# A change to a kernel

A Trainium2 kernel in raw Bass. Each change is traced through the code before it is run; then its result is given, and at the end why.

## The inputs

From the reference program:

~~~python
D_MODEL = 1024
BATCH = 1
SEQ = 1024
DEPTH = 1
DEC_BATCH = 1
DEC_SEQ = 64
PAST_LEN = 512
CHUNK = 64
D_LRU = 512
N_LRU_HEADS = 8
LRU_HEAD_DIM = D_LRU // N_LRU_HEADS
CONV_WIDTH = 4
LRU_C = 8.0
D_S5 = 512
S5_GROUP = 16
N_S5_GROUPS = D_S5 // S5_GROUP
S5_STATE = 64
D_MIX = D_LRU + D_S5
D_IN = 2 * D_LRU + D_S5
PEER_HEADS = 8
PEER_NKEYS = 128
PEER_EXPERTS = PEER_NKEYS * PEER_NKEYS
PEER_DQ = 256
PEER_TOPK = 16
PEER_BLOCK = 256
EPS = 1e-6
kernel_name = "hybrid_rglru_s5_peer_stream_step"
~~~

The reference program's inputs, by name, type and shape:

~~~text
x_prompt: float32 [1, 1024, 1024]
x_sample: float32 [1, 64, 1024]
cache_conv: float32 [1, 1, 3, 512]
state_lru: float32 [1, 1, 512]
state_s5_re: float32 [1, 1, 32, 64]
state_s5_im: float32 [1, 1, 32, 64]
c_prompt: float32 [1, 1024]
c_sample: float32 [1, 1024]
w_ada: float32 [1, 1024, 6144]
b_ada: float32 [1, 6144]
norm1: float32 [1, 1024]
norm2: float32 [1, 1024]
w_in: float32 [1, 1024, 1536]
conv_w: float32 [1, 4, 512]
conv_b: float32 [1, 512]
lru_wa: float32 [1, 8, 64, 64]
lru_ba: float32 [1, 512]
lru_wx: float32 [1, 8, 64, 64]
lru_bx: float32 [1, 512]
lru_lam: float32 [1, 512]
s5_a_re: float32 [1, 32, 64]
s5_a_im: float32 [1, 32, 64]
s5_log_dt: float32 [1, 32]
s5_b_re: float32 [1, 32, 64, 16]
s5_b_im: float32 [1, 32, 64, 16]
s5_c_re: float32 [1, 32, 16, 64]
s5_c_im: float32 [1, 32, 16, 64]
s5_d: float32 [1, 512]
s5_w_glu: float32 [1, 512, 512]
s5_b_glu: float32 [1, 512]
gn_lru: float32 [1, 512]
gn_s5: float32 [1, 512]
w_out: float32 [1, 1024, 1024]
peer_wq: float32 [1, 1024, 2048]
peer_keys: float32 [1, 8, 2, 128, 128]
peer_u: float32 [1, 16384, 1024]
peer_v: float32 [1, 16384, 1024]
norm_f: float32 [1024]
~~~

## The kernel

This version passes the check below. Parts that the changes do not touch are left out, as marked.

~~~python
from contextlib import ExitStack
import concourse.bass as bass
from concourse import mybir
F32 = mybir.dt.float32
F32R = mybir.dt.float32r
U32 = mybir.dt.uint32
ALU = mybir.AluOpType
ACT = mybir.ActivationFunctionType
AX = mybir.AxisListType
P = 128
DM = 1024
DK = DM // P
SEQ, DSEQ = 1024, 64
# ... lines 14 to 21 left out
G, GS, SP = 32, 16, 64
PAIRS = G // 2
HEADS, TOPK, NKEYS = 8, 16, 128
NTILE = 9
EPS = 1e-6
SLOTS = NC + 1 + NCS + 1
SFLAT = PAIRS * SLOTS
CHUNKS = [(0, 3, 384), (3, 3, 384), (6, 2, 320)]
NS = 4
NSC = NS * P
ND = NT - NSC
NB = ND // 64
DCHUNKS = [(0, 5, 320), (5, 4, 256)]
# ... lines 35 to 51 left out
PRM = 49936
W1 = NC + 1 + NCS
# ... lines 54 to 67 stand in the diff
IALL, PICK, WQ, KEYS, QT, SB, WK = 17920, 21376, 27136, 31232, 33280, 35456, 37760
CAND, CW2, D1, D0 = 38016, 40320, 42624, 44928
TURN = (4608, 5632, 6656, 7680, 23296, 24320, 47232, 48256)
HHI, HLO, RING, UR, UH, YSP, GATE, UVI, HROW = 0, 4608, 9216, 17408, 19456, 21504, 25600, 26112, 27136
PQ, CB, ITR = 9216, 31232, 47616
YB, WR, CBD, VR = 31232, 35840, 40448, 42752
XL, NF, JUNK4, G2L = 0, 17408, 18432, 19456
def trunk(nc, A, O):
    with ExitStack() as ctx:
        def sb(name, shape, dt=F32):
            return ctx.enter_context(nc.sbuf_tensor(name, shape, dt))
        def sem(name):
            return ctx.enter_context(nc.semaphore(name))
# ... lines 81 to 88 left out
        w_in_buf, y_sum_buf = placed("w", WR, 4608), placed("y_sum", YB, 4608)
        ring_buf, h_rows, y_rows = placed("ring", RING, 8192), placed("h_rows", HROW, 4096), placed("y_rows", YSP, 4096)
# ... lines 91 to 98 left out
        ident = sb("ident", [P, P])
# ... lines 100 to 111 left out
        ps = [ctx.enter_context(nc.psum_tensor(f"ps{i}", [P, 512], F32)) for i in range(8)]
        coef = nc.dram_tensor("coef_dram", (64, P, NB, 2, 64), F32, kind="Internal").ap()
        u_table = nc.dram_tensor("u_table", (NROWS, DM), F32, kind="Internal").ap()
        k0d = nc.dram_tensor("k0_dram", (GS, 4096), F32, kind="Internal").ap()
# ... lines 116 to 118 left out
        def ar(off, n, parts=P):
            return arena[0:parts, off:off + n]
        def seg(buf, off, n, parts=P):
            return buf[0:parts, off:off + n]
# ... lines 123 to 126 left out
        bb = ar(BBW, 512).rearrange("p (r n) -> p r n", r=2)
# ... lines 128 to 149 left out
        def slot(n):
            return seg(ring_buf, 1024 * n, 1024)
        S = {}
        def s(name):
            if name not in S:
                S[name] = sem(name)
            return S[name]
        plan, where = [], {}
        def jobs(stage, n, who):
            for i in range(n):
                where[stage, i] = len(plan)
# ... lines 161 to 176 stand in the diff
        jobs("mix", 36, "dve")
        jobs("h2T", 24, lambda i: "act" if i % 2 else "dve")
        n_stage = {}
        for (stage, i) in where:
            n_stage[stage] = max(n_stage.get(stage, 0), i + 1)
        emptied = {"act": s("banks_emptied_by_act"), "dve": s("banks_emptied_by_dve")}
        bank_full = s("bank_full")
        def empties(upto, e):
            return sum(p == e for p in plan[:upto])
        def bank_for(pe, stage, i):
            j = where[stage, i]
            if j >= 8:
                pe.wait_ge(emptied[plan[j - 8]], empties(j - 7, plan[j - 8]))
            return ps[j % 8]
        def filled(eng, stage, i):
            j = where[stage, i]
            eng.wait_ge(bank_full, j + 1)
            return ps[j % 8]
        def stage_emptied(eng, stage, n=None):
            upto = where[stage, (n or n_stage[stage]) - 1] + 1
            for e in ("act", "dve"):
                if empties(upto, e):
                    eng.wait_ge(emptied[e], empties(upto, e))
        block = ctx.enter_context(nc.Block())
        def group(q, e):
            return 8 * (q // 2) + 2 * e + q % 2
# ... lines 203 to 207 left out
        def modulated(eng, who, stage, dst, sc, sh):
            for j in range(8):
                for q in range(3):
# ... lines 211 to 213 left out
                    width, g = (512, 0) if q < 2 else (DSEQ, 1)
# ... lines 215 to 219 left out
                    else:
                        nc.vector.tensor_scalar(out, b[:, 0:width], sc[:, j, g:g + 1], mcol[:, sh + j, g:g + 1],
                                                ALU.mult, ALU.add).then_inc(emptied["dve"], 1)
        @block.sync
        def _(sp):
            def load(dst, src, name, n=16):
                sp.dma_start(dst, src).then_inc(s(name), n)
            load(prm[:, :], A["pack"], "params_in")
            load(ar(BADA, P, 48), A["b_ada"][0].rearrange("(j p) -> j p", p=P), "b_ada_in")
            load(ddg, A["ddiag"], "params_in")
            wv = A["w_ada"].rearrange("(k p) n -> p k n", p=P)
            wi = A["w_in"].rearrange("(k p) n -> p k n", p=P)
# ... lines 232 to 249 stand in the diff
                    sp.dma_start(O["conv_p"][:, m, :], ar(XAP + 1027 * m + 1024, 3)).then_inc(s("states_out"), 16)
                    sp.dma_start(O["conv_s"][:, m, :], ar(XAS + 67 * m + 64, 3)).then_inc(s("states_out"), 16)
            def load_mod(n):
                load(ar(MODB[n % 3], 1024).rearrange("p (k n) -> p k n", k=8),
                     wv[:, :, 2048 + P * n:2048 + P * n + P], f"w_ada_in{n % 3}")
# ... lines 255 to 261 stand in the diff
            for j in range(L):
                load(tv[GS * j:GS * j + GS, :, GS * j:P], kv[:, :, 0:P - GS * j], "toeplitz_in")
            sp.wait_ge(bank_full, where["z", 23] + 1)
            load_mod(2)
# ... lines 266 to 276 stand in the diff
            stage_emptied(sp, "g1")
            sp.dma_start(g2d, ar(G2B, 1024)).then_inc(s("g2_out"), 16)
            sp.wait_ge(s("ys5_ready"), 1)
            load(ar(X1, 8192).rearrange("p (k d) -> p k d", k=8), A["xp"], "x_again_in")
            load(ar(X1 + 8192, 1024, DSEQ), A["xs"], "x_again_in")
            sp.wait_ge(s("g2_out"), 16)
            sp.wait_ge(s("x1_ready"), NTILE)
# ... lines 284 to 286 left out
            stage_emptied(sp, "h2T")
# ... lines 288 to 292 left out
            def turn_table(i, first=False, last=False):
                for r in range(32):
# ... lines 295 to 298 left out
                    if not (last and r >= 27):
# ... lines 300 to 302 left out
                        load(turn_buf[b][:, :], A["ut"][bass.ds(32 * i + r + 5, 1)].rearrange("t p n -> (t p) n"),
                             f"ut_in{b}")
                    if r % 16 == 15 and not last:
                        h = r // 16
                        sp.wait_ge(s("s_full"), 4 * i + 2 * h + 2)
                        load(seg(wq_buf, 2048 * h, 2048),
# ... lines 309 to 311 left out
                turn_table(i)
            turn_table(HEADS // 2 - 1, last=True)
# ... lines 314 to 320 stand in the diff
            sp.wait_ge(s("h_split"), 2)
            for e in range(2):
                load(seg(u_in_buf, 1024 * e, 1024), A["ut"][e], f"u_in{e}")
# ... lines 324 to 330 stand in the diff
                     f"u_in{e}")
            def load_c(t, u):
                load(seg(c_in_buf, 1152 * u, 1152), coef[bass.ds(t, 1)].rearrange("t p b e n -> (t p) (b e n)"),
                     f"c_in{u}")
            def load_v(t, r):
                load(seg(v_in_buf, 2048 * r, 2048), A["vt"][bass.ds(t, 1)].rearrange("t p n -> (t p) n"), f"v_in{r}")
            def load_step(t, r, first=False):
                load_u(t, 0)
                sp.wait_ge(s("w_weighed"), 4 * t - 4)
                load_c(t, r % 2)
                load_u(t, 1)
# ... lines 342 to 359 stand in the diff
                for r in range(4):
                    load_step(4 * k + r, r)
            sp.wait_ge(s("s_bank_full"), 4 * 64)
            load(seg(g2_buf, 0, 1024), g2d, "g2_back")
            load(seg(x1_buf, 0, 8192), x1d[:, 0:8192], "x1_back")
            load(seg(x1_buf, 8192, 1024, DSEQ), x1d[0:DSEQ, 8192:9216], "x1_back")
            load(seg(norm_f_buf, 0, 1024), A["norm_f"], "norm_f_in")
            for t in range(8):
                sp.wait_ge(s("y_ready"), t + 1)
                sp.dma_start(O["yp"][:, t, :], seg(x1_buf, 1024 * t, 1024)).then_inc(s("y_out"), 16)
            sp.wait_ge(s("y_ready"), 9)
            sp.dma_start(O["ys"], seg(x1_buf, 8192, 1024, DSEQ)).then_inc(s("y_out"), 16)
# ... lines 372 to 374 left out
        def _(pool):
            nc.gpsimd.memset(ident[:, :], 0.0).then_inc(s("ident_zero"), 1)
# ... lines 377 to 383 left out
            nc.gpsimd.memset(ar(U8_, 4096, 1), 0.0).then_inc(s("u8_zero"), 1)
# ... lines 385 to 443 left out
            def u_row(g, p):
                if 8 * g + p >= 4:
                    pool.wait_ge(s("u_rows_done"), 8 * g + p - 3)
                else:
                    pool.wait_ge(s("c_full"), 8 * NB - 3 + p)
# ... lines 449 to 451 left out
                    pool.wait_ge(s("v_rows_done"), 8 * g + p - 3)
                gather(2 * (p % 4) + 1, v_table, 16 * g + 8 + p)
# ... lines 454 to 460 stand in the diff
                        u_row(g, p)
                    if g > 0:
                        v_row(g - 1, p)
        @block.tensor
        def _(pe):
            mm = nc.tensor.matmul
            full = lambda ins: ins.then_inc(bank_full, 1)
            pe.wait_ge(s("csil_ready"), 1)
            cs = csil[:, :].rearrange("p (k s) -> p k s", s=2)
            pe.wait_ge(s("const_ready"), 3)
            pe.wait_ge(s("b_ada_in"), 16)
            b = bank_for(pe, "biasT", 0)
            full(nc.tensor.transpose(b[:, 0:48], ar(BADA, P, 48), ident[0:48, 0:48]))
            b = bank_for(pe, "mod", 0)
            for n in range(4):
                pe.wait_ge(s(f"w_ada_in{n}"), 16)
                w = ar(WADA[n], 4096).rearrange("p (k n) -> p k n", k=8)
                for j in range(4):
                    for k in range(8):
# ... lines 480 to 497 stand in the diff
                        b = bank_for(pe, stage, 3 * j + q)
                        if q < 2:
                            for t in range(4):
                                last = nc.tensor.transpose(b[:, P * t:P * t + P], src(4 * q + t, j), ident[:, :])
                        else:
                            last = nc.tensor.transpose(b[:, 0:DSEQ], srcs(j), ident[0:DSEQ, 0:DSEQ])
                        full(last)
            pe.wait_ge(s("xn_ready"), NTILE)
            turn("h1T", 8, lambda t, j: ar(X0 + 1024 * t + P * j, P), lambda j: ar(X0 + 8192 + P * j, P, DSEQ))
            stage_emptied(pe, "h1T")
# ... lines 508 to 510 left out
            for t in range(NTILE):
                b = bank_for(pe, "us", t)
                c0, n = cols(t)
                for k in range(8):
                    last = mm(b[0:n, :], h[:, k, c0:c0 + n], w[:, k, :], start=k == 0, stop=k == 7)
                full(last)
            pe.wait_ge(s("xr_ready"), 1)
            for q in range(8):
                b = bank_for(pe, "rt", q)
# ... lines 520 to 526 stand in the diff
                b = bank_for(pe, "ug", q)
                for n, g in enumerate(range(3 * q, min(3 * q + 3, G))):
                    nc.tensor.transpose(b[:, W1 * n:W1 * n + P], ut[:, g, 0:P], ident[:, :])
                    last = nc.tensor.transpose(b[:, W1 * n + P:W1 * n + W1], u8[:, g], ident[0:NCS + 1, 0:NCS + 1])
                full(last)
            stage_emptied(pe, "rt")
            stage_emptied(pe, "ug")
            rt = ar(XR, 4096).rearrange("p (r a n) -> p r a n", r=2, a=PAIRS)
            for a in range(PAIRS):
                b = bank_for(pe, "v", a)
# ... lines 537 to 541 left out
            pe.wait_ge(s("w_z_in"), 16)
# ... lines 543 to 550 left out
            for m in range(ML):
                pe.wait_ge(s("xc_ready"), 2 * (m + 1))
                for gate, name in enumerate(("wa", "wx")):
                    for q in range(3):
                        b = bank_for(pe, "gate", 6 * m + 3 * gate + q)
                        width = CHUNKS[q][2]
# ... lines 557 to 560 left out
            tt = ar(TT, 4096).rearrange("p (g n) -> p g n", g=G)
            st = [ar(VV[r], SFLAT).rearrange("p (a n) -> p a n", a=PAIRS) for r in range(2)]
            for q in range(12):
                b = bank_for(pe, "y", q)
                for n, g in enumerate(y_groups(q)):
                    lo, pair = 64 * (g % 2), g // 2
                    out = b[:, W1 * n:W1 * n + W1]
                    mm(out, tt[:, g, :], ut[:, g, :], start=True, stop=False)
                    for r in range(2):
# ... lines 570 to 585 stand in the diff
                    j = (16 if q < 4 else 40) + 4 * (q % 2) + n
                    g = q // 2 % 2
                    last = mm(b[:, P * n:P * n + P], mcol[:, j, g:g + 1].to_broadcast([P, P]), ident[:, :],
                              start=True, stop=True)
                full(last)
# ... lines 591 to 593 left out
            for m in range(ML):
                for q, (k0, nk, width) in enumerate(CHUNKS):
# ... lines 596 to 601 left out
            for half in range(2):
                pe.wait_ge(s("sq_ready"), half + 1)
                for t in range(NTILE):
                    c0, n = cols(t)
# ... lines 606 to 612 left out
            for t in range(NTILE):
                c0, n = cols(t)
# ... lines 615 to 621 left out
            pe.wait_ge(s("xn2_ready"), NTILE)
# ... lines 623 to 626 left out
            def query(hd, hb, i, c, chunks, first=False):
# ... lines 628 to 630 left out
                for q in chunks:
                    k0, nk, width = CHUNKS[q]
# ... lines 633 to 638 left out
            def key_scores(hd, c, first=False):
# ... lines 640 to 644 left out
                for t in range(NTILE):
                    c0, n = cols(t)
# ... lines 647 to 701 left out
            def coef_block(b, first):
                for g in range(8):
# ... lines 704 to 706 left out
                    if not (first and g < 4):
                        pe.wait_ge(s("c_moved"), 16 * b + 2 * g - 6)
                    for j in range(8):
                        bank = ps[2 * (g % 4) + j // 4][:, :].rearrange("p (i n) -> p n i", n=4)
                        last = mm(bank[:, j % 4, :], ar(PQ + 2048 * (g % 4) + P * j, P),
# ... lines 712 to 715 left out
            with pe.Fori(1, NB // 2) as i:
                coef_block(2 * i, False)
                coef_block(2 * i + 1, False)
            coef_block(NB - 1, False)
# ... lines 720 to 726 stand in the diff
                if q == 0:
                    pe.wait_ge(s(f"u_lo_ready{e}"), t + 1)
                if not first:
# ... lines 730 to 736 stand in the diff
                d, (c0, nb, width) = m // 2, DCHUNKS[m % 2]
                if not (first and m < 4):
                    pe.wait_ge(s("y_added"), 16 * g + m - 3)
                for n in range(4):
                    r, e = 2 * wp + n // 2, n % 2
                    ow = 2304 * wp + 1152 * (n // 2) + ND * e + 64 * c0
                    last = mm(ps[4 + m % 4][:, 0:width], seg(v_in_buf, 2048 * r + 1024 * e + P * d, P),
                              seg(w_in_buf, ow, width), start=n == 0, stop=n == 3)
                last.then_inc(s("v_bank_full"), 1)
            def turn_step(k, r, first=False):
                wp, u = 1 - r // 2, r % 2
                g = 2 * k + (r // 2 - 1)
                for j in range(4):
                    scores(4 * k + r, j)
                    if u == 0 and j == 0:
                        for n in range(2):
                            pe.wait_ge(s(f"v_in{2 * wp + n}"), 16 * k + 16 * (r // 2))
                        pe.wait_ge(s("w_weighed"), 16 * k + 8 * (r // 2))
                    for m in (8 * u + 2 * j, 8 * u + 2 * j + 1):
                        values(g, wp, m, first)
            pe.wait_ge(s("h_split"), 2)
# ... lines 758 to 764 stand in the diff
                for r in range(4):
                    turn_step(k, r)
            for n in range(2, 4):
                pe.wait_ge(s(f"v_in{n}"), 16 * 16)
            pe.wait_ge(s("w_weighed"), 4 * 64)
# ... lines 770 to 772 left out
            for t in range(NS, NTILE):
                c0, n = cols(t)
# ... lines 775 to 781 left out
        def _(act):
            av = nc.scalar.activation
            done = lambda ins: ins.then_inc(emptied["act"], 1)
            act.wait_ge(s("params_in"), 32)
            av(csil[:, :], par("cT"), ACT.Sigmoid).then_inc(s("csig_ready"), 1)
            av(s5c[:, 0, :], par("ldt"), ACT.Exp).then_inc(s("s5_dt_ready"), 1)
            act.wait_ge(s("s5_lrdt_ready"), 1)
            av(s5c[:, 3, :], s5c[:, 1, :], ACT.Exp).then_inc(s("s5_mag_ready"), 1)
            av(s5c[:, 4, :], s5c[:, 1, :], ACT.Exp, scale=float(L)).then_inc(s("s5_mag_ready"), 1)
            act.wait_ge(s("lam_abs_ready"), 1)
            av(lrc[:, 4:8], lrc[:, 0:4], ACT.Exp, scale=-1.0).then_inc(s("lam_exp_ready"), 1)
            act.wait_ge(s("lam_w_ready"), 1)
            av(lrc[:, 12:16], lrc[:, 8:12], ACT.Ln).then_inc(s("lam_ln_ready"), 1)
            for f in range(2):
                act.wait_ge(s("phase_ready"), f + 1)
                av(s5c[:, 8 + 4 * f, :], s5c[:, 7 + 4 * f, :], ACT.Sin).then_inc(s("sin_ready"), 1)
                av(s5c[:, 9 + 4 * f, :], s5c[:, 7 + 4 * f, :], ACT.Sin, scale=0.5).then_inc(s("sin_ready"), 1)
            act.wait_ge(s("x_in"), 32)
            for t in range(NTILE):
                n = cols(t)[1]
                if t:
                    act.wait_ge(s("ssq1"), t)
                av(ar(JUNK0, 1024, n), ar(X0 + 1024 * t, 1024, n), ACT.Square, accum_out=ssq[0:n, t:t + 1]).then_inc(
                    s("ssq1"), 1)
# ... lines 806 to 817 stand in the diff
                b = filled(act, "us", t)
                n = cols(t)[1]
                if t < 8:
                    done(nc.scalar.copy(ut[:, :, 0:P].rearrange("p g (k i) -> p k g i", k=L)[:, t],
                                        b[:, :].rearrange("p (g i) -> p g i", g=G)))
                else:
                    done(nc.scalar.copy(ar(US_, 512, n), b[0:n, :]))
# ... lines 825 to 830 stand in the diff
                done(nc.scalar.copy(ar(UT_ + 3 * W1 * q, n), b[:, 0:n]))
            act.wait_ge(s("xa_clear"), 2 * ML)
            for m in range(4):
                for q, (k0, nk, width) in enumerate(CHUNKS):
                    b = filled(act, "z", 3 * m + q)
                    out = ar(XAP + 1027 * m + 3, SEQ).rearrange("p (c k) -> p k c", k=L)[:, k0:k0 + nk, :]
                    last = nc.scalar.copy(out, b[:, 0:P * nk].rearrange("p (k c) -> p k c", k=nk))
                    if q == 2:
                        out = ar(XAS + 67 * m + 3, DSEQ).rearrange("p (c k) -> p k c", k=L)
                        last = nc.scalar.copy(out, b[:, 256:320].rearrange("p (k c) -> p k c", k=L))
# ... lines 841 to 851 left out
            for m in range(ML):
                for gate, (dst, bias) in enumerate(((RG, "ba"), (IG, "bx"))):
                    for q in range(3):
                        b = filled(act, "gate", 6 * m + 3 * gate + q)
                        width = CHUNKS[q][2]
# ... lines 857 to 860 left out
            act.wait_ge(emptied["act"], empties(where["gate", 23] + 1, "act"))
            for m in range(ML):
                av(ar(TG + NT * m, NT), ar(RG + NT * m, NT), ACT.Tanh, scale=lrc[:, 20 + m:21 + m]).then_inc(
                    s("tanh_ready"), 1)
            act.wait_ge(s("tanh_ready"), 4)
            for m in range(ML):
                av(ar(RG + NT * m, NT), ar(RG + NT * m, NT), ACT.Exp, scale=lrc[:, 16 + m:17 + m]).then_inc(
                    s("decay_ready"), 1)
            for m in range(ML):
                av(ar(TG + NT * m, NT), ar(TG + NT * m, NT), ACT.Sqrt).then_inc(s("root_ready"), 1)
# ... lines 871 to 875 left out
            act.wait_ge(emptied["act"], empties(where["y", 11] + 1, "act"))
            for k in range(L):
                act.dma_start(yd.rearrange("m i j k n -> i j m k n")[:, :, :, k],
                              ut[GS * k:GS * k + GS].rearrange("p (j m) n -> p j m n", m=8)).then_inc(s("y_stored"), 16)
            act.wait_ge(s("y_stored"), 16 * L)
            gy = ar(GYT, 4352).rearrange("p (j n) -> p j n", j=4)
            yv = yd.rearrange("m i j k n -> (m i) j k n")
            with nc.allow_non_contiguous_dma(reason="eight columns of each group"):
                for j in range(4):
                    act.dma_start(gy[:, j, 0:SEQ].rearrange("p (k c) -> p k c", k=L), yv[:, j, :, 0:P]).then_inc(
# ... lines 886 to 891 stand in the diff
                done(nc.scalar.copy(ar(G1B + 512 * q if q < 4 else G2B + 512 * (q - 4), 512), b[:, :]))
            for m in range(ML):
                for q, (k0, nk, width) in enumerate(CHUNKS):
                    b = filled(act, "glu", 3 * m + q)
                    done(av(ar(YS5 + NT * m + P * k0, width), b[:, 0:width], ACT.Sigmoid, bias=par("bglu")[:, m:m + 1]))
            av(ar(SQ[0], 4352), ar(YL, 4352), ACT.Square).then_inc(s("sq_ready"), 1)
            act.wait_ge(s("ys5_ready"), 1)
            av(ar(SQ[1], 4352), ar(YS5, 4352), ACT.Square).then_inc(s("sq_ready"), 1)
            act.wait_ge(s("mean_squares_ready"), 4)
            av(ssq[:, 0:16], ssq[:, 18:34], ACT.Sqrt).then_inc(s("roots_ready"), 1)
            av(ssq[0:DSEQ, 16:18], ssq[0:DSEQ, 34:36], ACT.Sqrt).then_inc(s("roots_ready"), 1)
            for t in range(NTILE):
# ... lines 904 to 907 left out
                else:
                    act.wait_ge(s("ssq1"), NTILE)
                av(ar(JUNK3, 1024, n), ar(X1 + 1024 * t, 1024, n), ACT.Square, accum_out=rms3[0:n, t:t + 1]).then_inc(
                    s("ssq3"), 1)
            act.wait_ge(s("mean_squares_ready"), 6)
            av(rms3[:, 20:28], rms3[:, 10:18], ACT.Sqrt).then_inc(s("roots_ready"), 1)
            av(rms3[0:DSEQ, 28:29], rms3[0:DSEQ, 18:19], ACT.Sqrt).then_inc(s("roots_ready"), 1)
# ... lines 915 to 917 left out
            def softmax_exp(h):
                act.wait_ge(s("softmax_in"), h + 1)
                av(smx[:, 0:8, :], smx[:, 0:8, :], ACT.Exp)
                av(smx[0:DSEQ, 8, :], smx[0:DSEQ, 8, :], ACT.Exp).then_inc(s("softmax_exp"), 1)
            def table_moves(h, rs):
                for r in rs:
                    for half in range(2):
                        act.wait_ge(s("ut_full"), 32 * h + 2 * r + half + 1)
                        nc.scalar.copy(seg(turn_buf[r % 8], 512 * half, 512), ps[6 + half][:, :]).then_inc(
                            s("ut_moved"), 1)
            def head_moves(h, first):
                if not first:
                    act.wait_ge(s("s_full"), 2 * h)
                nc.scalar.copy(ar(WK, 256), ar(KEYS, 2048)[:, bass.ds(256 * h, 256)]).then_inc(s("kbuf_ready"), 1)
                def q_moves(c, qs):
                    for q in qs:
                        act.wait_ge(s("q_full"), 3 * (2 * h + c) + q + 1)
                        width = CHUNKS[q][2]
                        nc.scalar.copy(ar(QT + NT * c + 384 * q, width), ps[q][:, 0:width]).then_inc(s("q_moved"), 1)
                def s_moves(c):
# ... lines 938 to 942 left out
                    nc.scalar.copy(ar(SB + 1152 * c + 1024, P, DSEQ), ps[5][0:DSEQ, 0:P]).then_inc(s("s_moved"), 1)
# ... lines 944 to 955 left out
            nc.scalar.copy(h_hi[:, :].rearrange("p (k n) -> p k n", k=8),
                           seg(h2_buf, 0, 8704).rearrange("p (k n) -> p k n", k=8)[:, :, NSC:NT]).then_inc(
# ... lines 958 to 961 left out
            for n in range(2 * NS):
                act.wait_ge(s("rows_full"), n + 1)
                nc.scalar.copy(seg(h_rows, 512 * n, 512), ps[n][:, :]).then_inc(s("h_rows_ready"), 1)
# ... lines 965 to 967 left out
            for a in range(3):
                for q in range(2):
                    act.wait_ge(s("picksT_full"), 2 * a + q + 1)
                    width = (512, DSEQ)[q]
                    nc.scalar.copy(ar(ITR + ND * a + 512 * q, width), ps[2 * a + q][:, 0:width]).then_inc(
# ... lines 973 to 975 left out
            def u_first(t, e):
                act.wait_ge(s(f"u_in{e}"), 16 * t + 16)
                nc.scalar.copy(u_hi[:, 1024 * e:1024 * e + 1024], seg(u_in_buf, 1024 * e, 1024)).then_inc(
                    s(f"u_hi_ready{e}"), 1)
            def first_rows(b, g):
                at = PQ + 2048 * (g % 4)
                for j in range(8):
                    last = av(ar(at + P * j, P), iota[:, :], ACT.Square, scale=-1.0, bias=itc(0, b, 8 * g + j, 1))
# ... lines 984 to 986 left out
                av(rows, rows, ACT.Relu, scale=-1.0, bias=ones[:, :]).then_inc(s("i1_rows_ready"), 1)
            def move_block(b, buf, fresh=False, first=False, last=False):
                if first:
                    first_rows(b, 1)
# ... lines 991 to 997 stand in the diff
                        n0 = 8 * g + 4 * half
                        nc.scalar.copy(out[:, :, n0:n0 + 4],
                                       ps[2 * (g % 4) + half][:, :].rearrange("p (i n) -> p i n", n=4)).then_inc(
                            s("c_moved"), 1)
# ... lines 1002 to 1004 left out
            for e in range(2):
                u_first(0, e)
            move_block(1, 1, fresh=True)
            with act.Fori(1, NB // 2) as i:
# ... lines 1009 to 1033 stand in the diff
            for r in range(4):
                act_step(60 + r, r, last=r == 3)
            for d in range(8):
                act.wait_ge(s("y_added"), 16 * 31 + 2 * d + 2)
                for g, (c0, n) in enumerate(((0, SEQ - NSC), (SEQ - NSC, DSEQ))):
                    y = seg(y_sum_buf, ND * d + c0, n)
                    last = av(y, y, ACT.Identity, scale=mcol[:, 40 + d, g:g + 1])
                last.then_inc(s("y_scaled"), 1)
            for t in range(NTILE):
# ... lines 1043 to 1046 left out
                else:
                    act.wait_ge(s("ssq3"), NTILE)
# ... lines 1049 to 1051 left out
            av(rms4[:, 20:28], rms4[:, 10:18], ACT.Sqrt).then_inc(s("roots_ready"), 1)
            av(rms4[0:DSEQ, 28:29], rms4[0:DSEQ, 18:19], ACT.Sqrt).then_inc(s("roots_ready"), 1)
        @block.vector
        def _(dve):
# ... lines 1056 to 1061 left out
            def tt(o, a, b, op):
                return V.tensor_tensor(o, a, b, op)
            def ts(o, a, x, y, op0, op1=None):
                return V.tensor_scalar(o, a, x, y, op0, op1) if op1 is not None else V.tensor_scalar(o, a, x, None, op0)
            done = lambda ins: ins.then_inc(emptied["dve"], 1)
            C = lambda i: s5c[:, i, :]
# ... lines 1068 to 1089 left out
            for f in range(2):
                ph, t = C(7 + 4 * f), C(5)
# ... lines 1092 to 1099 left out
                ts(ph, ph, 3.1415925, -3.1415925, ALU.min, ALU.max).then_inc(s("phase_ready"), 1)
# ... lines 1101 to 1154 left out
            def rnorm(src, mid, root, n8, ns, width, nth):
                ts(mid[:, 0:n8], src[:, 0:n8], 1.0 / width, EPS, ALU.mult, ALU.add).then_inc(s("mean_squares_ready"), 1)
                ts(mid[0:DSEQ, n8:n8 + ns], src[0:DSEQ, n8:n8 + ns], 1.0 / width, EPS, ALU.mult, ALU.add).then_inc(
# ... lines 1158 to 1175 left out
            dd = ddg.rearrange("p (g i) -> p g i", g=G)
            link(tt(dd, dd, ident[0:GS, 0:GS].unsqueeze(1).to_broadcast([GS, G, GS]), ALU.mult))
            dve.wait_ge(s("ssq1"), NTILE)
# ... lines 1179 to 1183 left out
            def mod_columns(stage, j0, nj):
                b = filled(dve, stage, 0)
                m = mcol[:, j0:j0 + nj, :]
                dve.wait_ge(emptied["dve"], empties(where[stage, 0], "dve"))
                done(tt(m, b[:, 0:2 * nj].rearrange("p (j s) -> p j s", s=2), m, ALU.add))
                dve.wait_ge(emptied["dve"], empties(where[stage, 0] + 1, "dve"))
# ... lines 1190 to 1192 left out
                    s(name), 1)
            mod_columns("mod", 0, 16)
# ... lines 1195 to 1209 stand in the diff
                shp = [P, PAIRS, m]
                cmul(E[0][:, :, m + 1:2 * m + 1], E[1][:, :, m + 1:2 * m + 1], E[0][:, :, 1:m + 1],
                     E[1][:, :, 1:m + 1], E[0][:, :, m:m + 1].to_broadcast(shp), E[1][:, :, m:m + 1].to_broadcast(shp),
# ... lines 1213 to 1218 stand in the diff
                for r in range(2):
                    last = V.tensor_copy(vs[r][:, a, 1:SLOTS], b[:, W1 * r:W1 * r + W1])
                done(last)
# ... lines 1222 to 1224 left out
            stage_emptied(dve, "v")
# ... lines 1226 to 1233 left out
            t1, t2 = ar(T1, SFLAT), ar(T2, SFLAT)
# ... lines 1235 to 1272 left out
            for m in range(ML):
# ... lines 1274 to 1286 left out
                ct = lambda off, n: ar(off, n).rearrange("p (k c) -> p k c", k=L)
                tt(ct(YL + o, SEQ), tk(HS + o, SEQ), tk(GA + o, SEQ), ALU.mult)
# ... lines 1289 to 1295 stand in the diff
            tt(ar(YS5, 4352), ar(YS5, 4352), ar(GYT, 4352), ALU.mult).then_inc(s("ys5_ready"), 1)
            dve.wait_ge(s("sq_ready"), 2)
            for src, name in ((YL, "gnl"), (YS5, "gns")):
# ... lines 1299 to 1301 left out
            b = filled(dve, "rms", 0)
# ... lines 1303 to 1310 left out
            for t in range(NTILE):
                n, g = cols(t)[1], t // 8
                for nh in range(2):
# ... lines 1314 to 1318 left out
                    dve.wait_ge(emptied["dve"], empties(where["mix", 4 * t + 2 * nh] + 1, "dve"))
                    b = filled(dve, "mix", 4 * t + 2 * nh + 1)
                    done(V.scalar_tensor_tensor(out=m0, in0=b[0:n, :], scalar=rs, in1=m0, op0=ALU.mult, op1=ALU.add))
                    dve.wait_ge(emptied["dve"], empties(where["mix", 4 * t + 2 * nh + 1] + 1, "dve"))
# ... lines 1323 to 1327 left out
            dve.wait_ge(s("ssq3"), NTILE)
# ... lines 1329 to 1477 left out
            onehots(1, False)
            with dve.Fori(1, NB // 2) as i:
# ... lines 1480 to 1485 stand in the diff
                row = slot(2 * (p % 4))
                V.scalar_tensor_tensor(out=row, in0=row, scalar=1.0, in1=h_rows[:, bass.ds(1024 * tile_of[0], 1024)],
# ... lines 1488 to 1500 left out
            def add_up(t, m, first=False):
                c0, nb, width = DCHUNKS[m % 2]
# ... lines 1503 to 1513 left out
            def weigh(k, r, j):
                t, u, e, (c0, nb, width) = 4 * k + r, r % 2, j // 2, DCHUNKS[j % 2]
                if j == 0:
                    dve.wait_ge(s(f"c_in{u}"), 32 * k + 16 * (r // 2) + 16)
                dve.wait_ge(s("s_gelu"), 4 * t + j + 1)
                w = seg(w_in_buf, 1152 * r + ND * e + 64 * c0, width).rearrange("p (b n) -> p b n", n=64)
                c = seg(c_in_buf, 1152 * u, 1152).rearrange("p (b e n) -> p b e n", b=NB, e=2)[:, c0:c0 + nb, e, :]
                tt(w, w, c, ALU.mult).then_inc(s("w_weighed"), 1)
            def dve_step(k, r, early=False, last=False):
                t, u = 4 * k + r, r % 2
                g = 2 * k + (r // 2 - 1)
                for j in range(4):
# ... lines 1526 to 1528 left out
                    for n in range(2):
                        p = 2 * j + n
                        dot(t, u, p)
                        add_up(g, 8 * u + p, early)
# ... lines 1533 to 1535 left out
                    if j == 2 and not last:
                        u_rest(t + 1, 0)
# ... lines 1538 to 1556 stand in the diff
                for r in range(4):
                    dve_step(k, r)
# ... lines 1559 to 1589 left out
            dve.wait_ge(s("ssq4"), NTILE)
# ... lines 1591 to 1601 left out
def kernel(**inputs):
# ... lines 1603 to 1645 left out
    for name, shape in _ROWS.items():
        arrays[f"in_{name}"] = np.ascontiguousarray(data[name])
        assert arrays[f"in_{name}"].shape == shape, (name, arrays[f"in_{name}"].shape)
        A[name] = nc.dram_tensor(f"in_{name}", shape, F32, kind="ExternalInput").ap()
# ... lines 1650 to 1662 left out
~~~

## The check

Each version is built for the chip and then run in the instruction-level simulator with its race detector on. The run must end, and the outputs must be finite and agree with the reference within bounds. A version can fail by a data race, a semaphore race, a deadlock, NaN or inf, wrong values, a read of memory that it has not written, or a refusal by the build. The simulator fills memory that was never written with NaN and refuses most reads of bytes that still belong to an earlier tile.

## Change 1, to the kernel above

~~~diff
--- before.py
+++ after.py
@@ -54,14 +54,14 @@
 NMOD = 32
 X0, HT, WZ, WU = 0, 9216, 17920, 26112
 WADA = (9216, 13312, 30208, 34304)
-OC, K0, XR, TMP1152, JUNK0, BADA = 38400, 43008, 43008, 43008, 44160, 47360
+OC, K0, XR, TMP1152, JUNK0, BADA = 38400, 17920, 43008, 43008, 44160, 47360
 BBW, PWW, PWR, DDG, TMP256 = 48112, 48624, 48912, 49168, 49680
 EE, XRTMP, UT_, US_, U8_ = 0, 4416, 30464, 34848, 26112
 VV, T1, T2, MD = (4416, 6624), 35360, 43008, 45216
 XAP, XAS, XC, GA, TT = 26112, 8832, 0, 43760, 26112
 RG, IG, TG, HS, YL = 9216, 13568, 17920, 0, 17920
 WGLU, MODB = 22272, (35360, 36384, 24320)
-GYT, YS5, SQ = 26112, 34848, (9216, 13568)
+MROW, GYT, YS5, SQ = 38400, 26112, 34848, (9216, 13568)
 WOUT, X1, MT, JUNK3 = (4416, 39200), 22272, 31488, 32512
 G1B, G2B = 43760, 45808
 XN2, H2T = 0, 9216
@@ -161,16 +161,17 @@
                 plan.append(who(i) if callable(who) else who)
         jobs("biasT", 1, "dve")
         jobs("mod", 1, "dve")
-        jobs("k0", 8, "act")
         jobs("h1T", 24, lambda i: "act" if i % 2 else "dve")
         jobs("us", 9, "act")
         jobs("rt", 8, "act")
+        jobs("k0", 8, "act")
         jobs("ug", 11, "act")
         jobs("v", 16, "dve")
         jobs("z", 24, "act")
         jobs("gate", 24, "act")
         jobs("y", 12, "act")
-        jobs("modB", 1, "dve")
+        jobs("modB", 8, "act")
+        jobs("modT", 1, "dve")
         jobs("g1", 6, "act")
         jobs("glu", 12, "act")
         jobs("rms", 1, "dve")
@@ -232,18 +233,21 @@
             for n in range(4):
                 load(ar(WADA[n], 4096).rearrange("p (k n) -> p k n", k=8), wv[:, :, 512 * n:512 * n + 512],
                      f"w_ada_in{n}")
-                if n == 0:
+                if n == 1:
+                    sp.wait_ge(s("w_ada_in0"), 16)
+                if n == 3:
+                    sp.wait_ge(s("w_ada_in1"), 16)
                     load(ar(X0, 8192).rearrange("p (k d) -> p k d", k=8), A["xp"], "x_in")
                     load(ar(X0 + 8192, 1024, DSEQ), A["xs"], "x_in")
             load(ar(WU, 4096).rearrange("p (k n) -> p k n", k=8), wi[:, :, 1024:1536], "w_us_in")
-            load(ar(WZ, 8192).rearrange("p (k n) -> p k n", k=8), wi[:, :, 0:1024], "w_z_in")
-            sp.wait_ge(s("k0_ready"), 1)
-            sp.dma_start(k0d, ar(K0, 4096, GS)).then_inc(s("k0_out"), 16)
             stage_emptied(sp, "us")
-            sp.wait_ge(s("u8_zero"), 1)
             for k in range(L):
                 load(ar(U8_, 4096, NCS + 1).rearrange("p (g k i) -> p k g i", g=G, k=L)[1:NCS + 1, k],
                      ar(US_, 512)[8 * k:8 * k + 8, :].rearrange("p (g i) -> p g i", g=G), "u8_in")
+            sp.wait_ge(s("k0_ready"), 1)
+            sp.dma_start(k0d, ar(K0, 4096, GS)).then_inc(s("k0_out"), 16)
+            sp.wait_ge(s("k0_out"), 16)
+            load(ar(WZ, 8192).rearrange("p (k n) -> p k n", k=8), wi[:, :, 0:1024], "w_z_in")
             with nc.allow_non_contiguous_dma(reason="last rows of a channel-major buffer"):
                 stage_emptied(sp, "z", 12)
                 for m in range(ML):
@@ -255,7 +259,6 @@
             sp.wait_ge(s("state_ready"), 1)
             load_mod(0)
             load_mod(1)
-            sp.wait_ge(s("k0_out"), 16)
             sp.wait_ge(s("t_zeroed"), 1)
             tv = ar(TT, 4096).rearrange("p (g n) -> p g n", g=G)
             kv = k0d.rearrange("p (g n) -> p g n", g=G)
@@ -266,11 +269,15 @@
             load(ar(WGLU, 2048).rearrange("p (k n) -> p k n", k=4), A["w_glu"].rearrange("(k p) n -> p k n", p=P),
                  "w_glu_in")
             for n in range(3, NMOD):
-                sp.wait_ge(s("mod_done"), n - 2)
+                if n % 4 == 2:
+                    sp.wait_ge(bank_full, where["modB", n // 4 - 1] + 1)
+                else:
+                    sp.wait_ge(s("mod_done"), n - 2 - (n - 2) // 4)
                 load_mod(n)
             stage_emptied(sp, "y")
             sp.wait_ge(s("fin_ready"), 2)
             sp.dma_start(O["fin"], fin[:, :]).then_inc(s("states_out"), 16)
+            stage_emptied(sp, "modT")
             for half in range(2):
                 load(ar(WOUT[half], 4096).rearrange("p (k n) -> p k n", k=4),
                      A["w_out"][512 * half:512 * half + 512].rearrange("(k p) n -> p k n", p=P), "w_out_in")
@@ -314,7 +321,7 @@
             def store_block(b, buf):
                 sp.wait_ge(s("c_moved"), 16 * b + 16)
                 sp.dma_start(coef[:, :, bass.ds(b, 1), :, :].rearrange("g p b e n -> p g (b e n)"),
-                             ar(CB + 8192 * (1 - buf), 8192).rearrange("p (g n) -> p g n", g=64)).then_inc(
+                             ar(CB + 8192 * buf, 8192).rearrange("p (g n) -> p g n", g=64)).then_inc(
                     s(f"coef_out{buf}"), 16)
             sp.wait_ge(s("picksT_moved"), 6)
             sp.wait_ge(s("indices_ready"), 1)
@@ -324,7 +331,6 @@
             with sp.Fori(0, NB // 2) as i:
                 store_block(2 * i, 0)
                 store_block(2 * i + 1, 1)
-            store_block(NB - 1, 0)
             def load_u(t, e):
                 sp.wait_ge(s("s_bank_full"), 4 * t + 2 * e - 2)
                 load(seg(u_in_buf, 1024 * e, 1024), A["ut"][bass.ds(2 * t + e, 1)].rearrange("t p n -> (t p) n"),
@@ -342,18 +348,20 @@
                 if not first:
                     sp.wait_ge(s("v_bank_full"), 8 * t - 8 * (r % 2) - 16)
                 load_v(t, r)
+            sp.wait_ge(s("coef_out0"), 16 * (NB // 2))
+            sp.wait_ge(s("coef_out1"), 16 * (NB // 2))
+            sp.wait_ge(s("coef_first"), 16)
+            for t in range(2):
+                load_c(t, t)
             for e in range(2):
                 load_u(1, e)
+                load_v(e, e)
             load_u(2, 0)
-            sp.wait_ge(s("coef_out0"), 16 * (NB // 2 + 1))
-            sp.wait_ge(s("coef_out1"), 16 * (NB // 2))
-            for t in range(2):
-                load_c(t, t)
-            for t in range(2):
-                load_v(t, t)
+            sp.wait_ge(s("w_weighed"), 4)
+            sp.wait_ge(s("coef_upper"), 16)
+            sp.wait_ge(s("coef_rest"), 16)
+            load_c(2, 0)
             load_u(2, 1)
-            sp.wait_ge(s("w_weighed"), 4)
-            load_c(2, 0)
             load_v(2, 2)
             load_step(3, 3, True)
             with sp.Fori(1, 16) as k:
@@ -454,7 +462,6 @@
             pool.wait_ge(s("indices_ready"), 1)
             for b in range(8):
                 pool.wait_ge(s(f"table_out{b}"), 16 * 16)
-            nc.gpsimd.memset(y_rows[:, :], 0.0).then_inc(s("y_clear"), 1)
             for g in range(STEPS + 1):
                 for p in range(8):
                     if g < STEPS:
@@ -480,18 +487,6 @@
                         last = mm(b[:, 8 * n + 2 * j:8 * n + 2 * j + 2], w[:, k, P * j:P * j + P], cs[:, k, :],
                                   start=k == 0, stop=k == 7)
             full(last)
-            pe.wait_ge(s("oc_ready1"), 1)
-            oc = [ar(OC + 2304 * r, 2304).rearrange("p (a n) -> p a n", a=PAIRS) for r in range(2)]
-            for q in range(8):
-                b = bank_for(pe, "k0", q)
-                for e in range(4):
-                    g = group(q, e)
-                    lo, pair = 64 * (g % 2), g // 2
-                    for r in range(2):
-                        last = mm(b[0:GS, P * e:P * e + P],
-                                  bb[lo:lo + 64, r, GS * pair:GS * pair + GS], oc[r][lo:lo + 64, pair, 0:P],
-                                  start=r == 0, stop=r == 1)
-                full(last)
             def turn(stage, nd, src, srcs):
                 for j in range(nd):
                     for q in range(3):
@@ -520,7 +515,20 @@
                 for n in range(4):
                     last = nc.tensor.transpose(b[:, P * n:P * n + P], ar(XR + 512 * q + P * n, P), ident[:, :])
                 full(last)
+            pe.wait_ge(s("oc_ready1"), 1)
+            oc = [ar(OC + 2304 * r, 2304).rearrange("p (a n) -> p a n", a=PAIRS) for r in range(2)]
+            for q in range(8):
+                b = bank_for(pe, "k0", q)
+                for e in range(4):
+                    g = group(q, e)
+                    lo, pair = 64 * (g % 2), g // 2
+                    for r in range(2):
+                        last = mm(b[0:GS, P * e:P * e + P],
+                                  bb[lo:lo + 64, r, GS * pair:GS * pair + GS], oc[r][lo:lo + 64, pair, 0:P],
+                                  start=r == 0, stop=r == 1)
+                full(last)
             stage_emptied(pe, "us")
+            pe.wait_ge(s("u8_zero"), 1)
             pe.wait_ge(s("u8_in"), 16 * L)
             u8 = ar(U8_, 4096, NCS + 1).rearrange("p (g n) -> p g n", g=G)
             for q in range(11):
@@ -570,16 +578,23 @@
                         last = mm(out, oc[r][lo:lo + 64, pair, GS:GS + P], st[r][lo:lo + 64, pair, 0:W1],
                                   start=False, stop=r == 1)
                 full(last)
-            b = bank_for(pe, "modB", 0)
             for n in range(NMOD):
+                if n % 4 == 0:
+                    b = bank_for(pe, "modB", n // 4)
                 pe.wait_ge(s(f"w_ada_in{n % 3}"), 16 * (n // 3 + 2))
                 w = ar(MODB[n % 3], 1024).rearrange("p (k n) -> p k n", k=8)
                 for k in range(8):
-                    last = mm(b[:, 2 * n:2 * n + 2], w[:, k, :], cs[:, k, :], start=k == 0, stop=k == 7)
-                if n < NMOD - 1:
+                    last = mm(b[0:2, P * (n % 4):P * (n % 4) + P], cs[:, k, :], w[:, k, :], start=k == 0, stop=k == 7)
+                if n % 4 < 3:
                     last.then_inc(s("mod_done"), 1)
+                else:
+                    full(last)
+            stage_emptied(pe, "modB")
+            b = bank_for(pe, "modT", 0)
+            for n in range(NMOD):
+                last = mm(b[:, 2 * n:2 * n + 2], ar(MROW + P * n, P, 2), ident[0:2, 0:2], start=True, stop=True)
             full(last)
-            stage_emptied(pe, "modB")
+            stage_emptied(pe, "modT")
             for q in range(6):
                 b = bank_for(pe, "g1", q)
                 for n in range(4):
@@ -720,7 +735,7 @@
             pe.wait_ge(s("c_moved"), 16 * NB)
             parts = ((0, 0), (0, 1), (1, 0))
             ph = [v[:, :].rearrange("p (k n) -> p k n", k=8) for v in (h_hi, h_lo)]
-            def scores(t, j, first=False):
+            def scores(t, j, first=False, b0=0):
                 e, q = j // 2, j % 2
                 c0, nb, width = DCHUNKS[q]
                 w = [v[:, 1024 * e:1024 * e + 1024].rearrange("p (k n) -> p k n", k=8) for v in (u_hi, u_lo)]
@@ -730,7 +745,7 @@
                     pe.wait_ge(s("s_gelu"), 4 * t + j - 3)
                 for k in range(8):
                     for n, (a, b) in enumerate(parts):
-                        last = mm(ps[j][:, 0:width], w[a][:, k, :], ph[b][:, k, 64 * c0:64 * c0 + width],
+                        last = mm(ps[b0 + j][:, 0:width], w[a][:, k, :], ph[b][:, k, 64 * c0:64 * c0 + width],
                                   start=k == 0 and n == 0, stop=k == 7 and n == 2)
                 last.then_inc(s("s_bank_full"), 1)
             def values(g, wp, m, first=False):
@@ -758,7 +773,7 @@
             for j in range(4):
                 scores(0, j, True)
             for j in range(4):
-                scores(1, j)
+                scores(1, j, True, b0=4)
             for r in range(2, 4):
                 turn_step(0, r, True)
             with pe.Fori(1, 16) as k:
@@ -806,12 +821,6 @@
             act.wait_ge(s("mean_squares_ready"), 2)
             av(ssq[:, 18:26], ssq[:, 9:17], ACT.Sqrt).then_inc(s("roots_ready"), 1)
             av(ssq[0:DSEQ, 26:27], ssq[0:DSEQ, 17:18], ACT.Sqrt).then_inc(s("roots_ready"), 1)
-            act.wait_ge(s("ssq1"), NTILE)
-            for q in range(8):
-                b = filled(act, "k0", q)
-                k0 = group(q, 0)
-                done(nc.scalar.copy(ar(K0, 4096, GS).rearrange("p (g n) -> p g n", g=G)[:, k0:k0 + 7:2, :],
-                                    b[0:GS, :].rearrange("p (g n) -> p g n", g=4)))
             act.wait_ge(s("a1_ready"), 1)
             modulated(act, "act", "h1T", HT, a1, 0)
             for t in range(NTILE):
@@ -825,6 +834,11 @@
             for q in range(8):
                 b = filled(act, "rt", q)
                 done(nc.scalar.copy(ar(XR + 512 * q, 512), b[:, :]))
+            for q in range(8):
+                b = filled(act, "k0", q)
+                k0 = group(q, 0)
+                done(nc.scalar.copy(ar(K0, 4096, GS).rearrange("p (g n) -> p g n", g=G)[:, k0:k0 + 7:2, :],
+                                    b[0:GS, :].rearrange("p (g n) -> p g n", g=4)))
             for q in range(11):
                 b = filled(act, "ug", q)
                 n = W1 * (min(3 * q + 3, G) - 3 * q)
@@ -886,6 +900,9 @@
                         s("gy_in"), 16)
                     act.dma_start(gy[:, j, SEQ:NT].rearrange("p (k c) -> p k c", k=L), yv[:, j, :, P + 1:W1]).then_inc(
                         s("gy_in"), 16)
+            for q in range(8):
+                b = filled(act, "modB", q)
+                done(nc.scalar.copy(ar(MROW + 512 * q, 512, 2), b[0:2, :]))
             act.wait_ge(s("yl_ready"), 1)
             for q in range(6):
                 b = filled(act, "g1", q)
@@ -991,7 +1008,7 @@
                     first_rows(b, 3)
                 if not fresh:
                     act.wait_ge(s(f"coef_out{buf}"), 8 * (b - buf))
-                out = ar(CB + 8192 * (1 - buf), 8192).rearrange("p (i n) -> p i n", n=64)
+                out = ar(CB + 8192 * buf, 8192).rearrange("p (i n) -> p i n", n=64)
                 for g in range(8):
                     act.wait_ge(s("c_full"), 8 * b + g + 1)
                     for half in range(2):
@@ -1009,25 +1026,31 @@
                 move_block(2 * i, 0)
                 move_block(2 * i + 1, 1)
             move_block(NB - 1, 0, last=True)
-            def act_step(t, r, first=False, early=False, last=False):
+            def act_step(t, r, first=False, early=False, last=False, b0=0):
                 if r % 2 == 0 and not early:
                     act.wait_ge(s("v_bank_full"), 8 * t - 16)
                 for j in range(4):
                     c0, nb, width = DCHUNKS[j % 2]
                     o = 1152 * r + ND * (j // 2) + 64 * c0
                     act.wait_ge(s("s_bank_full"), 4 * t + j + 1)
-                    av(seg(w_in_buf, o, width), ps[j][:, 0:width], ACT.Gelu_apprx_tanh).then_inc(s("s_gelu"), 1)
+                    av(seg(w_in_buf, o, width), ps[b0 + j][:, 0:width], ACT.Gelu_apprx_tanh).then_inc(s("s_gelu"), 1)
                     if j == 0 and not first:
                         u_first(t, 1)
-                    if j == 2 and not last:
+                    if j == 2 and not (first or last):
                         u_first(t + 1, 0)
                 act.wait_ge(s("u_rows_done"), 8 * t + 8)
                 av(acts[:, r % 2, :], dots[:, r % 2, :], ACT.Gelu_apprx_tanh).then_inc(s("acts_ready"), 1)
-            act.wait_ge(s("coef_out1"), 16 * (NB // 2))
+            def store_last(t0, t1, name):
+                act.dma_start(coef[t0:t1, :, NB - 1, :, :].rearrange("g p e n -> p g (e n)"),
+                              ar(CB + P * t0, P * (t1 - t0)).rearrange("p (g n) -> p g n", n=P)).then_inc(s(name), 16)
+            act.wait_ge(s("c_moved"), 16 * NB)
+            store_last(0, 2, "coef_first")
+            store_last(36, 64, "coef_upper")
+            store_last(2, 36, "coef_rest")
+            u_first(1, 0)
+            act.wait_ge(s("coef_upper"), 16)
             for r in range(4):
-                if r == 3:
-                    act.wait_ge(s("coef_out0"), 16 * (NB // 2 + 1))
-                act_step(r, r, first=r == 0, early=True)
+                act_step(r, r, first=r == 0, early=True, b0=4 * (r == 1))
             with act.Fori(1, 15) as k:
                 for r in range(4):
                     act_step(4 * k + r, r)
@@ -1195,15 +1218,11 @@
             one_plus(a1, 8, "norm1", "a1_ready")
             dve.wait_ge(s("a1_ready"), 1)
             modulated(dve, "dve", "h1T", HT, a1, 0)
-            stage_emptied(dve, "k0")
-            kb = ar(K0, 4096, GS).rearrange("p (g n) -> p g n", g=G)[:, :, 0:GS]
-            tt(kb, kb, dd, ALU.add).then_inc(s("k0_ready"), 1)
             stage_emptied(dve, "h1T")
             E = [ar(EE + SFLAT * r, SFLAT).rearrange("p (a n) -> p a n", a=PAIRS) for r in range(2)]
             for r, v, c in ((0, 1.0, 14), (1, 0.0, 12)):
                 link(V.memset(E[r][:, :, 0:1], v))
                 link(V.tensor_copy(E[r][:, :, 1], C(c)))
-            dve.wait_ge(s("k0_out"), 16)
             cmul(f4(XR, 8), f4(XR + 2048, 8), dup(bb[:, 0, :], 8), dup(bb[:, 1, :], 8), pb(pwr[:, 0], 8),
                  pb(pwr[:, 1], 8), f4(XRTMP, 8), flag="xr_ready")
             for m in (1, 2, 4, 8, 16, 32, 64):
@@ -1213,6 +1232,9 @@
                      ar(XRTMP, PAIRS * m).rearrange("p (a m) -> p a m", m=m))
             for r in range(2):
                 link(V.tensor_copy(E[r][:, :, NC + 1:SLOTS], E[r][:, :, 0:NCS + 1]))
+            stage_emptied(dve, "k0")
+            kb = ar(K0, 4096, GS).rearrange("p (g n) -> p g n", g=G)[:, :, 0:GS]
+            tt(kb, kb, dd, ALU.add).then_inc(s("k0_ready"), 1)
             vs = [ar(VV[r], SFLAT).rearrange("p (a n) -> p a n", a=PAIRS) for r in range(2)]
             for a in range(PAIRS):
                 b = filled(dve, "v", a)
@@ -1289,7 +1311,7 @@
                 last = tt(ct(YL + o + SEQ, DSEQ), tk(HS + o + SEQ, DSEQ), tk(GA + o + SEQ, DSEQ), ALU.mult)
             last.then_inc(s("yl_ready"), 1)
             dve.wait_ge(s("yl_ready"), 1)
-            mod_columns("modB", 16, NMOD)
+            mod_columns("modT", 16, NMOD)
             one_plus(a2, 32, "norm2", "a2_ready")
             dve.wait_ge(s("gy_in"), 16 * 8)
             stage_emptied(dve, "glu")
@@ -1480,6 +1502,8 @@
                 onehots(2 * i, False)
                 onehots(2 * i + 1, False)
             onehots(NB - 1, False)
+            V.memset(y_rows[:, :], 0.0).then_inc(s("y_clear"), 1)
+            dve.wait_ge(s("y_clear"), 1)
             dve.wait_ge(s("h_rows_ready"), 2 * NS)
             def dot(g, u, p):
                 dve.wait_ge(s(f"ring_in{2 * (p % 4)}"), 32 * g + 16 * (p // 4) + 16)
@@ -1538,19 +1562,20 @@
             tile_of = [0, 0]
             for p in range(8):
                 dot(0, 0, p)
-                if p == 3:
+                if p == 4:
                     u_rest(1, 0)
+            for j in range(4):
+                weigh(0, 0, j)
             u_rest(1, 1)
             weights_of(0, 0)
-            dve.wait_ge(s("y_clear"), 1)
             for p in range(8):
                 dot(1, 1, p)
                 add_row(0, 0, p, True)
-                if p == 3:
+                if p > 3:
+                    weigh(0, 1, p - 4)
+                if p == 6:
                     u_rest(2, 0)
-            for r in range(2):
-                for j in range(4):
-                    weigh(0, r, j)
+            dve.wait_ge(s("coef_rest"), 16)
             for r in range(2, 4):
                 dve_step(0, r, early=True)
             with dve.Fori(1, 4) as k:
~~~

### Trace

1. The hunks in diff order.
 - `K0` moves to 17920 and `MROW` is new at 38400.
 - The plan places `k0` after `rt`, gives `modB` 8 ACT jobs and adds `modT`.
 - The x loads are throttled, and `WZ` is loaded after `k0_out`.
 - `load_mod` waits by group, and `w_out` waits for `modT`.
 - `store_block` and `move_block` swap the halves of `CB`.
 - The last coefficient block leaves in three ACT DMAs.
 - Startup loads are reordered, and the pool memset of `y_rows` goes to DVE.
 - PE moves `k0`, transposes the modB product and puts scores for t=1 in banks 4-7.
 - ACT moves the k0 copies, adds modB copies, calls `u_first(1, 0)` early and changes step 0.
 - DVE moves the k0 addition, drops its `k0_out` wait and interleaves `weigh` with the dots.

2. Startup memory. `X0` is 0..9216, and the WADA slots are 9216..13312, 13312..17408, 30208..34304 and 34304..38400. The x loads meet none of them. The two new waits ask for 16 on counters that have one load each by then.

3. Does the new `K0`, 17920..22016, hit anything live? `HT` ends at 9216+8704=17920, and WADA[1] ends at 17408. `WZ` shares the range, but its load follows `sp.wait_ge(s("k0_out"), 16)`. That wait follows `k0_ready`, which DVE raises after `stage_emptied(dve, "k0")`. The toeplitz load comes later on the same queue, so dropping its second wait loses nothing.

4. DVE no longer waits for `k0_out` before writing `XR` at 43008. Old K0 was the reason. `JUNK0` at 44160 also overlaps, but DVE has already waited `ssq1` for NTILE. ACT's removed `ssq1` wait guarded the K0/JUNK0 overlap, which is gone.

5. Bank order. Plan, PE and ACT all run h1T, us, rt, k0, ug. PE rt needs `xr_ready`, raised before DVE reaches its k0 wait. ACT needs nothing later from DVE for k0, so there is no cycle. SP loads `u8_in` before it waits `k0_ready`, and PE takes ug after k0. Partition 0 of U8_ is guarded by PE's new `u8_zero` wait, and the loads fill partitions 1..8.

6. Does `load_mod(n)` overwrite a weight in use? Buffer n%3 held n-3. n=3 waits `mod_done` 1, which is item 0. n=6 waits modB bank 0, which closes with item 3. n=7 waits 7-2-1=4, reached by items 0,1,2,4. n=30 waits bank 6, item 27. n=31 waits 29-7=22, matching items 0..28 less seven. Every trip is exact.

7. modB shapes. `cs[:, k, :]` is [128,2] stationary and `w[:, k, :]` is [128,128] moving, so the output is 2x128. Four groups sit in disjoint columns, each closed before the next start flag clears bits; the Trainium skill's PSUM page makes only interleaved open groups harmful. `modT` takes lhsT [2,128] and rhs [2,2], giving 128x2 in column 2n. ACT put rows 4q..4q+3 at MROW+512q, the place read by MROW+128n.

8. MROW is 38400..42496. OC is read by y matmuls; a full modB bank follows them on PE, whose matmuls complete in order. YS5 reaches 39200, but ACT writes it only after a glu bank is full, behind PE's modT wait. WOUT[1] starts at 39200, and SP now waits for modT. For modT DVE needs `yl_ready`, whose ACT inputs precede the modB copies. Nothing there needs w_out.

9. Coefficient halves, with NB=9. Buffer 0 is 31232..39424 and buffer 1 is 39424..47616. SP stores blocks 0,2,4,6 and 1,3,5,7, so both counters end at 64. Block 8 waits 8*8=64 before its copy. `out` has 128 rows of 64, meaning 128 elements per g, and `store_last` uses CB+128*t0. Ranges [0,2), [2,36) and [36,64) cover all 64. ACT first waits `c_moved` for 144.

10. Who overwrites block 8? ACT's w_in begins at 35840=31232+36*128, and ACT waits `coef_upper`. y_sum is 31232..35840; DVE waits `coef_rest`, while `coef_first` reaches it through SP's load and `c_in0`. Slot r=3 of w_in is 39296..40448 and enters buffer 1, yet ACT has lost its explicit `coef_out1` wait. `u_first(1, 0)` waits u_in0 at 32, a load SP issues after `coef_out1` 64, so that order holds too. c_in and v_in loads follow the same SP waits.

11. Does the early `u_first(1, 0)` overwrite u_hi while PE reads it? `load_u(1, 0)` waits `s_bank_full` 4-2=2, so both scores using e=0 have finished. Step 0 skips its old call, leaving the count right.

12. Banks 4-7. `scores(1, j, True, b0=4)` follows `c_moved` 144. The first values for m<4 skip `y_added`; could they meet the GELU reads? PE waits `w_weighed` 8, and the eighth weigh waits `s_gelu` 8. All four reads are over. Scores for t=2 in bank j wait `s_gelu` 5+j.

13. Startup liveness. DVE dots 0..4, then u_rest(1,0) needs u_hi_ready0, supplied in step 11. Weighs 0..3 need c_in0 and s_gelu 4, which need only bank 0..3 scores. u_rest(1,1) needs ACT's u_first(1,1), after bank count 5, which needs u_lo_ready0 at 2. ACT's row wait of 8 is already met. u_in0 at 48 needs bank count 6, then the remaining scores proceed. Weighs for t=1 finish at p=7; SP's `w_weighed` 4 is earlier. No cycle appears.

14. `y_rows` is 21504..25600 and overlaps turn buffers 23296 and 24320. Pool waited every `table_out{b}` before its memset; DVE now clears after `onehots(NB - 1, False)`. Is a DVE table wait present? The deciding lines (1329 to 1477) are left out. h_lo at 4608 covers turn buffers 0-3, and CB ends inside buffer 6 at 47232, so completion of table stores already had to precede other writers. No printed line shows a race or fixes buffers 4 and 5. DVE's `y_clear` self-wait orders its own later reads.

15. Ranking: no certain failure follows. The memset in step 14 is the open risk, a possible data race. The riskiest access visible is ACT's w_in write into old coefficient buffer 1, closed by u_in0 behind SP's `coef_out1` wait. The forecast is a pass.

Verdict before the run: it passes the check (chance of passing: 75 in 100).

### Result

The version passed the check. It also gave the right result on a Trainium2 chip.

## Why change 1 passed

A near version failed with a semaphore race:

~~~text
SemaphoreRace: SP (I-1114) waits for semaphore $156 coef_out1 >= 64, which can be met by SP (I-1109) (incremented it to 64) and also by Activation (I-11913) (incremented it to 80): on hardware the wait may pass after either.
~~~

From that version to this one:

~~~diff
--- before.py
+++ after.py
@@ -349,6 +349,7 @@
                     sp.wait_ge(s("v_bank_full"), 8 * t - 8 * (r % 2) - 16)
                 load_v(t, r)
-            sp.wait_ge(s("coef_out0"), 16 * (NB // 2 + 1))
+            sp.wait_ge(s("coef_out0"), 16 * (NB // 2))
             sp.wait_ge(s("coef_out1"), 16 * (NB // 2))
+            sp.wait_ge(s("coef_first"), 16)
             for t in range(2):
                 load_c(t, t)
@@ -358,5 +359,5 @@
             load_u(2, 0)
             sp.wait_ge(s("w_weighed"), 4)
-            sp.wait_ge(s("coef_out1"), 16 * (NB // 2 + 1))
+            sp.wait_ge(s("coef_upper"), 16)
             sp.wait_ge(s("coef_rest"), 16)
             load_c(2, 0)
@@ -1044,9 +1045,9 @@
                               ar(CB + P * t0, P * (t1 - t0)).rearrange("p (g n) -> p g n", n=P)).then_inc(s(name), 16)
             act.wait_ge(s("c_moved"), 16 * NB)
-            store_last(0, 2, "coef_out0")
-            store_last(36, 64, "coef_out1")
+            store_last(0, 2, "coef_first")
+            store_last(36, 64, "coef_upper")
             store_last(2, 36, "coef_rest")
             u_first(1, 0)
-            act.wait_ge(s("coef_out1"), 16 * (NB // 2 + 1))
+            act.wait_ge(s("coef_upper"), 16)
             for r in range(4):
                 act_step(r, r, first=r == 0, early=True, b0=4 * (r == 1))
~~~

The last coefficient block leaves from ACT while SP stores the other eight, so their completions could easily have shared counters. The near version did this: `store_last(36, 64, "coef_out1")` added ACT's 16 to a semaphore that SP's `store_block` also raises. SP's startup wait `sp.wait_ge(s("coef_out1"), 16 * (NB // 2))` asks for 64. The message reports that SP's increment to 64 and ACT's to 80 could both meet it. A wait that another issuer's increment can also meet is a race when that increment is ordered neither after the wait nor after the increments that the wait counted. ACT's store is ordered after neither SP's wait nor SP's fourth store into `coef_out1`.

This version names ACT's stores `coef_first`, `coef_upper` and `coef_rest`. `coef_out0` and `coef_out1` then count only SP's four stores each, ending at 64. The Trainium skill's DMA page says completion is not ordered by issue and that DMAs sharing a semaphore can fill each other's count.

The separate counters also guard reuse of the memory. ACT waits `coef_upper` before its first GELU writes from 35840. DVE waits `coef_rest` before its first `add_up`. SP waits `coef_first` before `load_c(0, 0)`. ACT's r=3 slot, 39296..40448, reaches into old buffer 1. It is held by `u_first(1, 0)`, whose `u_in0` count of 32 needs a load that SP issues after `coef_out1` reaches 64.

The trace in hindsight. Steps 9 and 10 decided it: they give 64 as the end of both SP counters and name the three ACT stores' waits. They never ask whether another engine's increment could meet SP's wait, which is the near version's fault, so the pass was reached with that risk only implicitly closed. Step 14 rested on left-out lines for turn buffers 4 and 5. The simulator pass settles that doubt for the checker: no race was reported on the `y_rows` memset. The chip run gave the right result, which does not by itself prove the ordering there.

To carry over. When part of a series of DMA stores moves to another issuing engine, list every increment of the old semaphore and check each wait on it, including waits at a lower value; give the moved stores their own counters unless, for each wait that does not count their increments too, those are ordered after that wait or after the increments that it counted, and recheck each reuse of the stored bytes.
